# A change to a kernel

A Trainium2 kernel in raw Bass. Each change is traced through the code before it is run; then its result is given, and at the end why.

## The inputs

From the reference program:

~~~python
D_MODEL = 1024
BATCH = 1
SEQ = 256
DEPTH = 2
ATT_HEADS = 8
ATT_QK_DIM = 64
ATT_V_DIM = 2 * ATT_QK_DIM
ATT_QK_WIDTH = ATT_HEADS * 2 * ATT_QK_DIM
ATT_WIDTH = ATT_HEADS * ATT_V_DIM
ROPE_THETA = 10000.0
Q_BLOCK = 128
CONV_WIDTH = 1024
CONV_KERNEL = 31
DN_HEADS = 8
DN_HEAD_DIM = 128
DN_WIDTH = DN_HEADS * DN_HEAD_DIM
DN_SHORT_CONV = 4
DN_CHUNK = 64
N_BRANCHES = 3
RMS_EPS = 1e-6
LN_EPS = 1e-5
IN_WIDTHS = (ATT_QK_WIDTH, ATT_QK_WIDTH, ATT_WIDTH, ATT_WIDTH,
             2 * CONV_WIDTH, CONV_WIDTH,
             DN_WIDTH, DN_WIDTH, DN_WIDTH, DN_WIDTH, DN_HEADS, DN_HEADS,
             N_BRANCHES * D_MODEL)
IN_DIM = sum(IN_WIDTHS)
_first_inputs = first_inputs
_narrow_inputs = first_inputs
CTX_LEN = 256
GRID_W = 64
N_HEADS = 8
N_KV_HEADS = 2
KV_GROUP = N_HEADS // N_KV_HEADS
HEAD_DIM = 128
ATTN_WIDTH = N_HEADS * HEAD_DIM
KV_WIDTH = N_KV_HEADS * HEAD_DIM
ROPE_AXIS_DIM = HEAD_DIM // 2
HYENA_WIDTH = D_MODEL // 2
HYENA_PROJ = 3 * HYENA_WIDTH
def setup_inputs(seed=0):
    out = dict(first_inputs(seed))
    for name, value in second_inputs(seed + 1).items():
        if name != "x":
            out[name + "_2"] = value
    return out
def setup_inputs(seed=0):
    import zlib
    import numpy as np
    out = dict(_drawn_inputs(seed))
    spreads = {}
    factors = {'ctx_2': 5.777,
     'b_mod_2': 5.959,
     'norm_mix_2': 3.162,
     'q_norm_2': 8.0,
     'k_norm_2': 8.0,
     'conv_b_2': 8.0,
     'filt_b1_2': 3.381,
     'filt_b2_2': 4.342,
     'filt_freq_2': 6.013,
     'norm_ffn_2': 2.822}
    for name, (base, spread) in spreads.items():
        noise = np.random.default_rng([zlib.crc32(name.encode()), seed]).standard_normal(out[name].shape)
        drawn = base * np.exp(spread * noise) if base else spread * noise
        out[name] = jnp.asarray(drawn.astype(out[name].dtype))
    for name, factor in factors.items():
        out[name] = (out[name] * factor).astype(out[name].dtype)
    return out
~~~

## The kernel

This version passes the check below. Parts that the changes do not touch are left out, as marked.

~~~python
import math
import numpy as np
import concourse.bass as bass
from concourse import mybir
from contextlib import ExitStack
P = 128
D = 1024
KD = D // P
T = 256
NT = T // P
DEPTH = 2
HEADS = 8
# ... lines 13 to 23 left out
TWO_PI = 2.0 * math.pi
# ... lines 25 to 29 left out
MOD_COLS = 32
MOD_TILES = P // MOD_COLS
# ... lines 32 to 113 left out
    at, out = 0, {}
# ... lines 115 to 127 left out
EARLY_CZ = 4
# ... lines 129 to 133 left out
    out, at = {}, 0
# ... lines 135 to 140 left out
MOD_PARTS = [(0, 3), (3, 5), (5, 6)]
# ... lines 142 to 157 left out
    both = []
    for row, turn, out in zip(spread(rows, len(outs)), spread([None] + turns[:-1], len(outs)), outs):
        both += turn + row + [out]
    both = [x for x in both if x] + turns[-1:]
# ... lines 162 to 167 left out
    at, end = 0, gaps[0]
# ... lines 169 to 175 left out
    at = len(DELTA_START) + u * len(GAPS)
    return iter(delta_fill(l)[at:at + len(GAPS)])
def branch_gates(l):
    gates = [("d_out", l, i) for i in range(0, 2 * KD, 2)]
# ... lines 180 to 188 left out
def chunk_order():
# ... lines 190 to 209 left out
    for l in range(DEPTH):
# ... lines 211 to 224 left out
        for half in range(FF_PARTS[l]):
            add("gu", max(2, 2 * KF * half // FF_PARTS[l]), 2 * KF * (half + 1) // FF_PARTS[l])
            add("down", KD * half, KD * (half + 1))
# ... lines 228 to 230 left out
ORDER = chunk_order()
MOD_TURNS = [("modt", l, i) for l in range(DEPTH) for i in range(MODS)]
CHUNK = {x: j for j, x in enumerate(ORDER)}
DRAINED, count = {}, 0
# ... lines 235 to 242 stand in the diff
        return 2 * KD if i % 2 == 0 else 0
    if name == "v2":
        return 2 * KD if i == 0 else 0
    if name == "oh" and i % 2:
        return KH
    return {"down": KF // FF_PARTS[l], "mod": 4 * KD, "modt": 0}.get(name, KD)
def is_split(name, l, i):
    if name == "oa" and l == 0:
        return i % 2 == 0
    return name not in ("mod", "modt")
# ... lines 253 to 258 stand in the diff
    t = s = 0
    for j, (name, l, i) in enumerate(ORDER):
        n = n_tiles(name, l, i)
        last = j + {"v": 1, "v2": 3}.get(name, 0)
        stream += [last] * n
# ... lines 264 to 275 left out
    for t, m, place, reader, at, own in pieces:
        before = (t // TILES - RING + 1) * TILES
# ... lines 278 to 284 left out
PIECES = piece_table()
def held_steps():
    held = {}
    for l in range(DEPTH):
        parts = KD * FF_PARTS[l]
        groups = [[("d_out", l, i) for i in range(1, 2 * KD, 2)], [("w_out", l, m) for m in range(KD)],
                  [("oh", l, i) for i in range(2 * KD)], [("w_out2", l, m) for m in range(KD)],
# ... lines 292 to 298 stand in the diff
HELD = held_steps()
PIECE_OF = {piece[0]: piece for piece in PIECES}
N_TILES = sum(n_tiles(name, l, i) for name, l, i in ORDER)
N_LOADS = -(-N_TILES // (TILES * RING)) * RING
def build(nc, w_stream, params, fw4, pos, xT, ctxT, consts, out):
# ... lines 304 to 309 left out
    MUL, ADD, SUB, MAX = ALU.mult, ALU.add, ALU.subtract, ALU.max
    ctx = ExitStack()
    with ctx:
# ... lines 313 to 317 left out
        def sem(name):
            if name not in made:
                made[name] = ctx.enter_context(nc.semaphore(name))
            return made[name]
# ... lines 322 to 331 left out
        X = sb("X", KD, 2 * T)
        XL = typed("XL", START["X"], KD, 2 * T)
        H = sb("H", KD, 2 * T)
        HL = typed("HL", START["H"], KD, 2 * T)
        HH = sb("HH", KD, 2 * T, dt=F32R)
# ... lines 337 to 361 left out
        ps = ctx.enter_context(nc.psum_tensor("ps", [P, 4, 512], F32))
        ps_flat = ps[:, :, :].rearrange("p a b -> p (a b)")
        def C(name, at=0, n=None):
# ... lines 365 to 367 left out
        def PR(name, at=0, n=1):
            a = PARAM_AT[name] + at
            return prm[:, a:a + n]
# ... lines 371 to 381 left out
        DN = cut(big, 8432, 24, T)
        CV = X[:, :, T:2 * T]
        MG = H[:, :, T:2 * T]
        AT_S = cut(at_buf, 0, 2, 2 * T)
        AT_A = cut(at_buf, 1024, 2, 2 * T)
        AT_T = cut(at_buf, 2048, 2, 2 * T)
        CVH, CVL = HH[:, :, T:2 * T], XL[:, :, T:2 * T]
# ... lines 389 to 402 left out
        BETA, G, GC, NGC, BEG, B0, B1, B2 = (ba[:, j, :].rearrange("p (c h) -> p c h", c=NT) for j in range(8))
        EXA = ba[:, 8, 0:HEADS]
# ... lines 405 to 410 stand in the diff
        N_TOK = [2 * T, T]
        Q2_ = cut(big, 0, HEADS, 2 * T)
# ... lines 413 to 416 left out
        VX = cut(big, 10240, KH, 2 * T)
# ... lines 418 to 425 left out
        MG2L = [cut(big_r, at, KH, 2 * T)[:, m, :] for at in (4096, 8192) for m in range(KH)]
        MG2H = cut(big_r, 0, KD, 2 * T)
# ... lines 428 to 433 stand in the diff
        YFT = sq.rearrange("p (a b) -> p a b", a=4)
        ANGI = cut(at_buf, 0, T).bitcast(I32)
# ... lines 436 to 440 left out
        NORM_USER = {1: ("ag", 1, 0), 3: ("k2", 0, 0), 4: ("gu", 0, 0), 5: ("k2", 1, 0), 6: ("gu", 1, 0)}
        mix_norm = [3, 5]
        ffn_norm = [4, 6]
        HN_BASE1 = lambda l: 6 * l
# ... lines 445 to 449 left out
        DQ_N, DK_N, ATT_N, DO_N = (0, 1), (2, 3), 4, 5
# ... lines 451 to 454 left out
        DK_FIRST = 22
# ... lines 456 to 462 stand in the diff
        def in_place(i):
            return by_log(i) and i % 6 != ATT_N
        def x_done(i, m=KD - 1):
            name, l = {1: ("w_out", 0), 2: ("w_out", 1), 4: ("w_out2", 0), 5: ("down", 0), 6: ("w_out2", 1), 7: ("down", 1)}[i]
            return TAKE[name, l, m + (KD * (FF_PARTS[l] - 1) if name == "down" else 0)] + 1
# ... lines 468 to 488 left out
        def _(pool):
            links = [0]
            def link(ins):
                links[0] += 1
                ins.then_inc(sem("pool_link"), 1)
                pool.wait_ge(sem("pool_link"), links[0])
# ... lines 495 to 497 left out
            def ahead(j):
                while split[0] < len(PIECES) and PIECES[split[0]][4] <= HELD.get(j, j):
                    t, n, place, reader, step, who, count = PIECES[split[0]][:7]
                    split[0] += 1
                    if who:
                        continue
                    cols = slice(t % TILES * P, (t % TILES + n) * P)
                    slot = t // TILES % RING
                    pool.wait_ge(sem("high_ready"), split[0])
                    pool.tensor_tensor(ring_lo[:, slot, cols], ring[:, slot, cols],
                                       ring_hi[:, place * P:(place + n) * P].bitcast(F32), SUB).then_inc(sem(LOW_READY[0]), 1)
            def drained(name, l, i):
                ahead(CHUNK[name, l, i])
                pool.wait_ge(sem("drained"), DRAINED[name, l, i])
            def zero_conv_pad():
                pool.memset(U[:, :, 0:CONV_K - 1], 0.0).then_inc(sem("conv_pad"), 1)
            def conv_gate(l):
                for m in range(KD):
                    a, g = taken("ag", l, 2 * m), taken("ag", l, 2 * m + 1)
                    drained("ag", l, 2 * m + 1)
                    pool.tensor_tensor(U[:, m, CONV_K - 1:], take[:, a, 0:T], take[:, g, 0:T], MUL)\
                        .then_inc(sem("take_used"), 2)
            def times_z(name, l, m, branch, high, low):
                drained(name, l, m)
# ... lines 522 to 524 left out
                pool.tensor_tensor(low[:, m, :], branch[:, m, :], high[:, m, :].bitcast(F32), SUB).then_inc(sem("take_used"), 1)
            def merge(name, l, m, first):
                g, y = taken(name, l, 2 * m), taken(name, l, 2 * m + 1)
                drained(name, l, 2 * m + 1)
                if first:
                    pool.tensor_tensor(MG[:, m, :], take[:, g, 0:T], take[:, y, 0:T], MUL).then_inc(sem("take_used"), 2)
                else:
                    link(pool.tensor_tensor(take[:, y, 0:T], take[:, g, 0:T], take[:, y, 0:T], MUL))
                    pool.tensor_tensor(MG[:, m, :], MG[:, m, :], take[:, y, 0:T], ADD).then_inc(sem("take_used"), 2)
            def add_to_x(name, l, n, first=0):
                for m in range(KD):
                    drained(name, l, first + m)
                    pool.tensor_tensor(X[:, m, 0:n], X[:, m, 0:n], take[:, taken(name, l, first + m), 0:n], ADD)\
                        .then_inc(sem("take_used"), 1)
            for l in range(DEPTH):
# ... lines 540 to 543 left out
                if l == 0:
                    pool.wait_ge(sem("lam_dots"), 1)
# ... lines 546 to 552 stand in the diff
                ahead(CHUNK["az", l, 2])
                pool.wait_ge(sem("hn_done"), HN_BASE1(l) + ATT_N + 1)
                for m in range(KD):
                    times_z("az", l, m, QK, AOH, AOL)
                for m in range(KD):
                    merge("a_out", l, m, False)
                for m in range(KD):
                    y = taken("d_out", l, 2 * m + 1)
                    drained("d_out", l, 2 * m + 1)
                    link(pool.tensor_tensor(take[:, y, 0:T], DGATE[:, m, :], take[:, y, 0:T], MUL))
                    pool.tensor_tensor(MG[:, m, :], MG[:, m, :], take[:, y, 0:T], ADD).then_inc(sem("take_used"), 1)
# ... lines 564 to 567 left out
            for l in range(DEPTH):
                n = N_TOK[l]
                for h in range(HEADS if l == DEPTH - 1 else 0):
# ... lines 571 to 574 left out
                    pool.tensor_tensor(A2L[:, h, :], Q2_[:, h, 0:T], A2H[:, h, :].bitcast(F32), SUB).then_inc(sem("a2_low"), 1)
                for m in range(KD):
                    g, y = taken("oa", l, 2 * m), taken("oa", l, 2 * m + 1)
                    drained("oa", l, 2 * m + 1)
                    pool.tensor_tensor(MG2[m][:, 0:n], take[:, g, 0:n], take[:, y, 0:n], MUL).then_inc(sem("take_used"), 2)
                for m in range(KD):
                    g, y = taken("oh", l, 2 * m), taken("oh", l, 2 * m + 1)
                    drained("oh", l, 2 * m + 1)
                    link(pool.tensor_tensor(take[:, y, 0:n], take[:, g, 0:n], take[:, y, 0:n], MUL))
                    pool.tensor_tensor(MG2[m][:, 0:n], MG2[m][:, 0:n], take[:, y, 0:n], ADD).then_inc(sem("take_used"), 2)
                add_to_x("w_out2", l, n)
                per = KF // FF_PARTS[l]
                for part in range(FF_PARTS[l]):
                    for i in range(per):
                        j = 2 * (part * per + i) + 1
                        drained("gu", l, j)
                        pool.tensor_tensor(AF[l][:, i, :], AF[l][:, i, :], take[:, taken("gu", l, j), 0:n], MUL)\
# ... lines 592 to 594 left out
        def _(act):
            split = [0]
            def ahead(j):
                while split[0] < len(PIECES) and PIECES[split[0]][4] <= HELD.get(j, j):
                    t, n, place, reader, step, who, count = PIECES[split[0]][:7]
                    split[0] += 1
                    cols = slice(t % TILES * P, (t % TILES + n) * P)
                    slot = t // TILES % RING
                    act.wait_ge(sem(f"weights{slot}"), 16 * (t // TILES // RING + 1))
                    if reader is not None:
                        act.wait_ge(sem("chunk_ready"), reader + 1)
                    act.activation(ring_hi[:, place * P:(place + n) * P], ring[:, slot, cols], ACT.Copy)\
                        .then_inc(sem("high_ready"), 1)
# ... lines 608 to 611 left out
            def drain(j, dst, func=ACT.Copy, n=T):
                act.activation(dst, ready(j)[:, 0:n], func).then_inc(sem("drained"), 1)
            def to_take(name, l, i, func=ACT.Copy, n=T):
# ... lines 615 to 618 left out
                drain(CHUNK[name, l, i], take[:, q % 4, 0:n], func, n)
            def drain_fill(items):
                for name, l, i in items:
                    if name == "mod":
                        k = MODS * l + i
                        if k >= 2:
                            act.wait_ge(sem("drained"), DRAINED[MOD_TURNS[k - 2]])
                        act.activation(mod_rows[:, i % 2, :], ready(CHUNK[name, l, i]), ACT.Copy).then_inc(sem("drained"), 1)
                    elif name == "modt":
                        drain(CHUNK[name, l, i], mod[:, l, 4 * i:4 * i + 4, :].rearrange("p a b -> p (a b)"), n=8)
                    elif name == "dz":
# ... lines 630 to 641 stand in the diff
                if 12 * l + j >= 2:
                    act.wait_ge(sem("hconv"), 12 * l + j - 1)
                s0 = (j % 2) * 2
                act.activation(hraw[:, s0:s0 + ns, 1:T + 1],
                               ready(CHUNK["hy2", l, j])[:, 0:n].rearrange("p (s t) -> p s t", s=ns), ACT.Copy)\
                    .then_inc(sem("drained"), 1)
# ... lines 648 to 650 left out
            def inverse_root(dst, sums, eps, scale, done):
                roots[0] += 1
                act.activation(dst, sums, ACT.Ln, bias=eps, scale=scale).then_inc(sem("log_root"), 1)
                act.wait_ge(sem("log_root"), roots[0])
                act.activation(dst, dst, ACT.Exp, scale=-0.5).then_inc(sem(done), 1)
# ... lines 656 to 680 left out
            def modulate(i, l, which):
                n = N_NORM[i]
                act.wait_ge(sem("mod_done"), len(MOD_PARTS) * l + which + 1)
# ... lines 684 to 697 left out
                    .then_inc(sem("hn_sq"), 1)
# ... lines 699 to 703 left out
                    act.wait_ge(sem("hn_done"), i)
# ... lines 705 to 710 left out
                    act.activation(hn[:, 0:cols], ps_flat[:, 0:cols], ACT.Sqrt, bias=eps6, scale=scale).then_inc(sem("hn_rms"), 1)
            def filter_sin(l, k):
                act.wait_ge(sem("f_arg"), 3 * l + k + 1)
                act.activation(HQ[0:64, :], RR[0:64, 0, :], ACT.Sin).then_inc(sem("f_sin"), 1)
            def filter_spectrum(l):
                act.wait_ge(sem("kf_ready"), l + 1)
                act.activation(KFT, ps[:, :, :], ACT.Copy).then_inc(sem("kf_done"), 1)
# ... lines 718 to 756 left out
            def delta(l, u):
                i = 4 * l + u
                gaps = unit_gaps(l, u)
                def fill():
                    drain_fill(whole(next(gaps)))
# ... lines 762 to 782 left out
                act.activation(DN[:, 2 * u:2 * u + 2, :], ps[:, 3, :].rearrange("p (a b) -> p a b", a=2), ACT.Copy).then_inc(sem("d_out"), 1)
# ... lines 784 to 792 left out
            for l in range(DEPTH):
# ... lines 794 to 826 left out
                        act.activation(MGQ, DN[:, 0:8, :], ACT.Square).then_inc(sem("hn_sq"), 2)
                    if j == 18:
                        act.wait_ge(sem("dn_silu"), 24 * l + 16)
                        act.activation(sq.rearrange("p (a b) -> p a b", a=8), DN[:, 8:16, :], ACT.Square).then_inc(sem("hn_sq"), 2)
# ... lines 831 to 837 left out
                act.activation(EXA, PR("dn_a_log", l * HEADS, HEADS), ACT.Exp).then_inc(sem("exp_a"), 1)
                row, turn = mods(l, "gates")
                drain_fill([("cz", l, 0), ("cz", l, 1)])
# ... lines 841 to 844 left out
                for m in range(KD):
                    if m == KD // 2:
                        drain_fill([("cz", l, 2)])
                    act.activation(CV[:, m, :], CV[:, m, :], ACT.Silu, bias=PR("conv_ln_b", l * KD + m),
                                   scale=PR("conv_ln_w", l * KD + m)).then_inc(sem("ln_silu"), 1)
                drain_fill([turn, ("cz", l, 3)])
# ... lines 851 to 869 left out
                act.wait_ge(sem("d_out"), 4 * (l + 1))
                if l == DEPTH - 1:
                    act.dma_start(W4[0:64, :], fw4[0]).then_inc(sem("w4_loaded"), 16)
                hn_square(DN[:, 0:8, :])
                gates = branch_gates(l)
                drain_fill(gates[:1])
# ... lines 876 to 902 stand in the diff
                        if k == KD // 2:
                            drain_fill(norm_mods(1, "after"))
# ... lines 905 to 924 left out
            def gated(name, l, i, m, which):
# ... lines 926 to 932 left out
                ins.then_inc(sem("drained"), 1)
            for l in range(DEPTH):
# ... lines 935 to 937 left out
                for j in range(2):
                    drain(CHUNK["k2", l, j], K2_[:, j, :], n=2 * T)
                drain_fill(norm_mods(mix_norm[l], "turns"))
                act.wait_ge(sem("drained"), DRAINED["k2", l, 1])
# ... lines 942 to 947 left out
                        act.wait_ge(sem("drained"), DRAINED["q2", l, j])
# ... lines 949 to 983 left out
                for i in range(2 * KD):
                    drain_fill([("oh", l, i)])
# ... lines 986 to 995 left out
                def hidden_high(i):
                    act.wait_ge(sem("take_used"), TAKE["gu", l, 2 * i + 1] + 1)
                    act.activation(AFH[l][:, i % per, :], AF[l][:, i % per, :], ACT.Copy).then_inc(sem("af_high"), 1)
                for i in range(KF):
                    drain(CHUNK["gu", l, 2 * i], AF[l][:, i % per, :], ACT.Silu, n)
# ... lines 1001 to 1009 left out
                    if i % per == per - 1:
                        hidden_high(i)
                        act.wait_ge(sem("mod_done"), len(MOD_PARTS) * (l + 1))
# ... lines 1013 to 1020 left out
        def _(dve):
            links = [0]
            def link(ins):
# ... lines 1024 to 1030 stand in the diff
                c3 = TWO_PI - c1 - c2
# ... lines 1032 to 1044 stand in the diff
                if i == 0:
                    dve.wait_ge(sem("loaded"), 32)
                    dve.wait_ge(sem("first_tables"), 16)
                dve.wait_ge(sem("norm_rms"), i + 1)
                for k in range(KD):
                    dve.scalar_tensor_tensor((H if dst is None else dst)[:, k, 0:n], X[:, k, 0:n], PR(gain, at + k),
# ... lines 1051 to 1056 left out
            def low_part(i, k):
                n = N_NORM[i]
                dve.wait_ge(sem("h_high"), KD * SPLIT_NORMS.index(i) + k + 1)
                dve.tensor_tensor(HL[:, k, 0:n], H[:, k, 0:n], HH[:, k, 0:n].bitcast(F32), SUB).then_inc(sem("norm_h"), 1)
# ... lines 1061 to 1075 left out
            def norm_over(i, l, which):
                n = N_NORM[i]
                norm_sum(i)
                dve.wait_ge(sem("mod_done"), len(MOD_PARTS) * l + which + 1)
# ... lines 1080 to 1095 left out
            def head_norm(i, dst, gain, pieces=1, first=0):
                a, b = dst.shape[1] // pieces, dst.shape[2]
                dve.wait_ge(sem("hn_rms"), i + 1)
                for q in range(pieces):
                    if q:
                        yield
                    r = (ps_flat if in_place(i) else hn)[:, first + q * a * b:first + (q + 1) * a * b]
                    d = dst[:, q * a:(q + 1) * a, :]
                    if not by_log(i):
                        link(dve.reciprocal(r, r))
                    ins = dve.scalar_tensor_tensor(d, d, gain, r.rearrange("p (a b) -> p a b", a=a), MUL, MUL)
                ins.then_inc(sem("hn_done"), 1)
            def all_of(pieces):
                for piece in pieces:
                    pass
# ... lines 1111 to 1141 left out
            def attention_scores(l, it):
# ... lines 1143 to 1146 left out
                if i >= 2:
                    dve.wait_ge(sem("att_weights"), i - 1)
                s = AT_S[:, i % 2, :].rearrange("p (m k) -> p m k", m=2)[:, :, 0:e]
                mask = C("causal1", P, P) if b == 0 else C("causal1")
                dve.scalar_tensor_tensor(s, ps[:, 0:2, 0:e], QK_S,
                                         rep(mask, 2), MUL, ADD).then_inc(sem("att_masked"), 1)
                dve.wait_ge(sem("att_masked"), i + 1)
                dve.tensor_reduce(at_m[:, i % 2, :], s, AX.X, MAX, negate=True).then_inc(sem("att_max"), 1)
            def attention_weights(l, it):
# ... lines 1156 to 1158 left out
                if i >= 2:
                    dve.wait_ge(sem("att_turn"), i - 1)
# ... lines 1161 to 1168 stand in the diff
                dve.wait_ge(sem("att_o"), i + 1)
# ... lines 1170 to 1175 stand in the diff
                dve.wait_ge(sem("ba_ready"), l + 1)
                link(dve.tensor_tensor(B0, BA[:, :, HEADS:], rep(PR("dn_dt_bias", l * HEADS, HEADS), NT), ADD))
                dve.scalar_tensor_tensor(B1, B0, -1.0, B0, MUL, MAX).then_inc(sem("abs_a"), 1)
            def delta_log(l):
                dve.wait_ge(sem("ln_abs"), l + 1)
                link(dve.tensor_scalar(GC, B1, 1.0, None, ADD))
                link(dve.tensor_scalar(NGC, GC, -1.0, None, ADD))
# ... lines 1183 to 1205 left out
            def pre_decay(l, u):
                dve.wait_ge(sem("d_ug"), 4 * l + u + 1)
                dve.tensor_tensor(q4(DTS[u % 2]), q4(ps[:, 0, :]), rep(C("later"), 4), ADD).then_inc(sem("d_dt"), 1)
# ... lines 1209 to 1305 left out
            dve.tensor_reduce(lam[:, 0:4], lqp.rearrange("p (a d) -> p a d", a=4), AX.X, ADD).then_inc(sem("lam_dots"), 1)
# ... lines 1307 to 1313 left out
            def rope(i, qk, cos, sin):
# ... lines 1315 to 1321 left out
                dve.tensor_tensor(qk, cut(at_buf, 0, 2, T), turned, ADD).then_inc(sem("rope"), 1)
            split = [0]
            def ahead(j):
                while split[0] < len(PIECES) and PIECES[split[0]][4] <= HELD.get(j, j):
                    t, n, place, reader, step, who, count = PIECES[split[0]][:7]
                    split[0] += 1
                    if not who:
                        continue
                    cols = slice(t % TILES * P, (t % TILES + n) * P)
                    slot = t // TILES % RING
                    dve.wait_ge(sem("high_ready"), split[0])
                    dve.tensor_tensor(ring_lo[:, slot, cols], ring[:, slot, cols],
                                      ring_hi[:, place * P:(place + n) * P].bitcast(F32), SUB).then_inc(sem(LOW_READY[1]), 1)
            def modulation(l, part):
                first, end = (x * KD for x in MOD_PARTS[part])
                dve.wait_ge(sem("drained"), DRAINED["modt", l, end * P // 512 - 1])
                bias = PR("b_mod", l * N_MOD * KD + first, end - first)
                ins = dve.tensor_tensor(mod[:, l, first:end, :], mod[:, l, first:end, :], wide(bias, 2), ADD)
                if part < 2:
                    link(ins)
# ... lines 1342 to 1355 stand in the diff
                for half in range(2):
                    ins = dve.tensor_tensor(VTK[:, 2 * half:2 * half + 2, :], ps[:, 2 * half:2 * half + 2, :],
                                            DECAY.rearrange("p (a b) -> p a b", a=NT), MUL)
                ins.then_inc(sem("h4_done"), 1)
            for l in range(DEPTH):
# ... lines 1361 to 1367 left out
                last = conv31(l, KD - 2)
                for t in range(CONV_EARLY):
                    next(last)
                for j in range(0, 24, 2):
# ... lines 1372 to 1384 left out
                    if j == LN_MEAN:
                        dve.wait_ge(sem("ln_mean"), l + 1)
                        dve.scalar_tensor_tensor(CV, rep(ps[:, 0, 0:T], KD), -1.0 / D, CV, MUL, ADD).then_inc(sem("ln_centered"), 1)
                dve.wait_ge(sem("tables"), 32)
                half_norm(l, DK_N, 0, 8, 1.0)
                dve.wait_ge(sem("ln_rms"), l + 1)
# ... lines 1391 to 1399 stand in the diff
                        attention_out(l, it - LAG - 1)
                    if it == 0:
                        delta_log(l)
                    if it == GATES_AT + 1:
                        delta_decay(l)
                    if it == 16:
# ... lines 1406 to 1423 stand in the diff
                        filter_decay(0)
                    dve.wait_ge(sem("mg_high"), KD * l + m + 1)
                    dve.tensor_tensor(MGL[:, m, :], MG[:, m, :], MGH[:, m, :].bitcast(F32), SUB).then_inc(sem("mg_low"), 1)
# ... lines 1427 to 1444 left out
            def hyena_conv(l, j):
                n, ns = N_TOK[l], N_SEQ[l]
                dve.wait_ge(sem("drained"), DRAINED["hy2", l, j])
                s0 = (j % 2) * 2
                dst = (X0, X1, VX)[j // 4][:, j % 4, 0:n].rearrange("p (s t) -> p s t", s=ns)
# ... lines 1450 to 1462 left out
            for l in range(DEPTH):
# ... lines 1464 to 1493 left out
                for s in range(ns):
# ... lines 1495 to 1513 left out
                    dve.tensor_tensor(X0L[:, :, s * T:(s + 1) * T], X0P, high.bitcast(F32), SUB).then_inc(sem("hyena"), 1)
                for m in range(KD):
                    if l == DEPTH - 1:
                        ahead(CHUNK["oh", l, 2 * m + 1])
                    dve.wait_ge(sem("mg2_high"), KD * l + m + 1)
                    dve.tensor_tensor(MG2L[m][:, 0:n], MG2[m][:, 0:n], MG2H[:, m, 0:n].bitcast(F32), SUB).then_inc(sem("mg2_low"), 1)
                norm_over(ffn_norm[l], l, 1)
                if l == 1:
                    modulation(1, 2)
# ... lines 1523 to 1529 stand in the diff
                    ahead(CHUNK["gu", l, 2 * i + 1])
                    dve.wait_ge(sem("af_high"), KF * l + i + 1)
                    dve.tensor_tensor(AFL[l][:, c, :], AF[l][:, c, :], AFH[l][:, c, :].bitcast(F32), SUB).then_inc(sem("af_low"), 1)
            for m in range(KD):
                ahead(CHUNK["down", DEPTH - 1, m])
            norm(7, "norm_final", 0)
        @block.tensor
        def _(pe):
# ... lines 1538 to 1557 left out
            def bank_free(j):
                if j >= 4:
# ... lines 1560 to 1562 left out
                    else:
                        pe.wait_ge(sem("drained"), DRAINED[name, l, i])
# ... lines 1565 to 1571 left out
            def chunk_parts(name, l, i, k, rhs, n, arrived=None):
# ... lines 1573 to 1576 left out
                for c in range(k):
# ... lines 1578 to 1583 left out
                    elif name == "mod":
                        part = slice(c % MOD_TILES * MOD_COLS, (c % MOD_TILES + 1) * MOD_COLS)
# ... lines 1586 to 1594 left out
            def turn_rows(l, i):
# ... lines 1596 to 1599 left out
                pe.wait_ge(sem("drained"), DRAINED["mod", l, i])
# ... lines 1601 to 1612 left out
            def fill(items):
                for item in items:
                    if item[0] == "part":
                        if not started:
                            started.append(parts_by_name(*item[1]))
                        next(started[0])
                    elif item[0] == "modt":
                        turn_rows(*item[1:])
                    else:
                        for chunk_of in started or [parts_by_name(*item)]:
                            for part in chunk_of:
                                pass
                        started.clear()
            def parts_by_name(name, l, i):
                if name == "mod":
                    return chunk_parts(name, l, i, KD, None, 512)
                n = N_TOK[l] if name in ("hy2", "oa", "oh") else T
                if i % 2 == 0 or name in ("cz", "az", "dz", "hy2"):
                    return chunk_parts(name, l, i, KD, parts_of(HH, HL, n), n)
                if name in ("c_out", "a_out", "d_out"):
                    z, src = {"c_out": ("cz", parts_of(CVH, CVL, T)), "a_out": ("az", parts_of(AOH, AOL, T)),
                              "d_out": ("dz", parts_of(DNH, DNL, T))}[name]
# ... lines 1635 to 1640 stand in the diff
                if name == "oh":
                    return chunk_parts(name, l, i, KH, parts_of(X0H, X0L, n), n)
# ... lines 1643 to 1645 left out
            def filter_step(l, step):
                if step < 3:
                    if step == 0:
                        lhsT, rhs = PR("filt_w1", l * 64, 64)[0:33], C("zT")[0:33]
                        if l == 0:
                            pe.wait_ge(sem("hn_done"), HN_BASE1(1) + DO_N + 1)
                        else:
                            pe.wait_ge(sem("norm_rms"), ffn_norm[0] + 1)
                    else:
                        lhsT, rhs = PR(f"filt_w{step + 1}", l * 64, 64)[0:64], HQ[0:64, :]
                        pe.wait_ge(sem("f_sin"), 3 * l + step)
                    pe.matmul(ps[0:64, 1, 0:T], lhsT, rhs, start=True, stop=True).then_inc(sem("f_ready"), 1)
                elif step == 3:
                    pe.wait_ge(sem("f_sin"), 3 * l + 3)
                    pe.wait_ge(sem("w4_loaded"), 16 * (l + 1))
                    for half in range(2):
                        for tt in range(NT):
                            ins = pe.matmul(ps[:, 2 * half + tt, :], HQ[0:64, tt * P:(tt + 1) * P],
                                            W4[0:64, half * HY:(half + 1) * HY], start=True, stop=True)
                    ins.then_inc(sem("h4_ready"), 1)
                else:
                    pe.wait_ge(sem("h4_done"), l + 1)
                    for ft in range(4):
                        for q in range(4):
                            table = C("dft_fwd") if q < 2 else DFT_BWD
                            ins = pe.matmul(ps[:, ft, :], table[:, (q % 2) * N_FFT + ft * P:(q % 2) * N_FFT + (ft + 1) * P], VTK[:, q, :], start=q == 0, stop=q == 3)
                    ins.then_inc(sem("kf_ready"), 1)
# ... lines 1673 to 1682 left out
            def head_norm(i, cols, squares=sq.rearrange("p (a b) -> p a b", b=T)):
                pe.wait_ge(sem("hn_sq"), i + 1)
                for b in range(cols // 512):
                    ins = pe.matmul(ps[:, b, :], ones, squares[:, 2 * b:2 * b + 2, :], start=True, stop=True)
                ins.then_inc(sem("hn_ss"), 1)
# ... lines 1688 to 1703 left out
            def attention_scores(l, it):
                i = 2 * HEADS * l + it
                h, b = it // 2, it % 2
                e = P * (b + 1)
                if i >= 1:
                    pe.wait_ge(sem("att_masked"), i)
                for m in range(2):
                    r = slice(m * QK_DIM, (m + 1) * QK_DIM)
                    ins = pe.matmul(ps[:, m, 0:e], QK[r, h, b * P:(b + 1) * P], QK[r, HEADS + h, 0:e],
                                    start=True, stop=True)
                ins.then_inc(sem("att_scores"), 1)
            def attention_turn(l, it):
                i = 2 * HEADS * l + it
                pe.wait_ge(sem("att_weights"), i + 1)
# ... lines 1718 to 1732 left out
            def half_norm(l, norms, half, squares):
                i = HN_BASE1(l) + norms[half]
                pe.wait_ge(sem("hn_sq"), HN_BASE1(l) + norms[1] + 1)
                if half or norms is DK_N:
                    pe.wait_ge(sem("hn_done"), i)
# ... lines 1738 to 1740 left out
            def delta_gates(l):
# ... lines 1742 to 1750 left out
                pe.wait_ge(sem("hn_done"), HN_BASE1(l) + DK_N[1] + 1)
# ... lines 1752 to 1771 left out
            def delta_pre(l, u, step):
                i = 4 * l + u
                dst = ps[:, 0 if u else step, :]
# ... lines 1775 to 1777 left out
                        pe.wait_ge(sem("hn_rms"), HN_BASE1(l) + ATT_N + 1)
# ... lines 1779 to 1830 left out
                            pe.wait_ge(sem("d_out"), i)
# ... lines 1832 to 1877 left out
            for l in range(DEPTH):
# ... lines 1879 to 1892 left out
                        pe.wait_ge(sem("drained"), DRAINED["qk", l, 15])
# ... lines 1894 to 1930 left out
                fill(delta_fill(l)[0])
                for step in range(4):
                    delta_pre(l, 0, step)
                fill(delta_fill(l)[1])
                delta_turn(l, 0)
                for u in range(UNITS):
                    delta(l, u)
# ... lines 1938 to 1948 stand in the diff
            fill(norm_mods(2, "turns"))
            norm(3)
# ... lines 1951 to 1975 left out
            for l in range(DEPTH):
# ... lines 1977 to 1982 left out
                for j in range(8):
# ... lines 1984 to 1986 left out
                    if j == 5:
                        pe.wait_ge(sem("hn_rms"), i + 1)
# ... lines 1989 to 1994 left out
                        pe.wait_ge(sem("hn_rms"), i + 2)
# ... lines 1996 to 1999 left out
                        pe.wait_ge(sem("hn_done"), i + (1 if jj == 0 else 2 if jj < 3 else 3))
                        if jj == 0:
                            pe.wait_ge(sem("hn_rms"), i + 3)
# ... lines 2003 to 2064 left out
def lay_out(inp):
# ... lines 2066 to 2075 left out
    rest = {(name, l): tiles_of(a[key][l]) for name, key in names.items() for l in range(DEPTH)}
# ... lines 2077 to 2104 left out
    at = 0
# ... lines 2106 to 2174 left out
~~~

## The check

Each version is built for the chip and then run in the instruction-level simulator with its race detector on. The run must end, and the outputs must be finite and agree with the reference within bounds. A version can fail by a data race, a semaphore race, a deadlock, NaN or inf, wrong values, a read of memory that it has not written, or a refusal by the build. The simulator fills memory that was never written with NaN and refuses most reads of bytes that still belong to an earlier tile. The race detector takes semaphore waits and drains, with what follows from them, as order. Queue order serves between TensorE's matmuls and transposes, except in the row-tile case below; on another engine it does not order a compute instruction's write after an earlier compute instruction's read, whatever the distance. It also counts as data races, when nothing orders them, two engines on one PSUM bank and 32-partition quadrant, reads included; two matmuls from different row tiles of one tiling mode into one bank and quadrant; and two Pool instructions in which different Q7 cores both read or both write the same 16 partitions, the cores being counted from each operand's start partition. A wait on an engine's compute instruction covers its earlier compute instructions. Most reads of SBUF or PSUM bytes last written under another tensor's name are refused, padding included.

## Change 1, to the kernel above

~~~diff
--- before.py
+++ after.py
@@ -235,8 +235,8 @@
 for x in ORDER:
     count += x[0] != "dn"
     DRAINED[x] = count
-TAKEN = [x for x in ORDER if x[0] in ("ag", "cz", "c_out", "az", "a_out", "w_out", "oa", "oh", "w_out2", "down")
-         or (x[0] in ("gu", "d_out") and x[2] % 2)]
+TAKEN = [x for x in ORDER if x[0] in ("ag", "c_out", "az", "a_out", "w_out", "oa", "oh", "w_out2", "down")
+         or (x[0] in ("gu", "d_out") and x[2] % 2) or (x[0] == "cz" and x[2] >= EARLY_CZ)]
 TAKE = {x: q for q, x in enumerate(TAKEN)}
 def n_tiles(name, l, i):
     if name == "v":
@@ -253,6 +253,8 @@
 def vector_splits(name, l, i):
     if name == "d_out":
         return i % 2 and i > 1
+    if name == "w_out" and i == 0:
+        return True
     return l == DEPTH - 1 and (name in ("w_out2", "down") or (name == "oh" and i >= 3))
 def piece_table():
     ends, readers, pieces, stream = [], [], [], []
@@ -292,7 +294,7 @@
                   [("down", l, i) for i in range(parts - KD, parts)]]
         for group in groups:
             last = CHUNK[group[-1]]
-            need = [piece[4] for piece in PIECES if piece[8] <= last]
+            need = [piece[4] for piece in PIECES if piece[8] <= last + (group[0][0] == "d_out")]
             start = max([CHUNK[group[-3]]] + need)
             held.update({j: start for j in range(start, last + 1)})
     return held
@@ -405,6 +407,8 @@
         BA = ps[:, 3, 256:288].rearrange("p (c n) -> p c n", c=NT)
         BA_ROWS, BA_T = ps[0:16, 3, 0:T], rstd[0:16, 0:T]
         GCS = ps[:, 3, 288:304].rearrange("p (c h) -> p c h", c=NT)
+        EARLY_Z = [ps[:, 2, 0:T], ps[:, 2, T:2 * T]]
+        AT_W = ps[:, 2, T:2 * T]
         GATES_AT = 1
         QK_S = QK_DIM ** -0.5
         DN_S = P ** -0.5
@@ -428,6 +432,7 @@
         W4 = cut(at_buf, 0, 2 * HY)
         HQ = cut(at_buf, 1024, T)
         RR = cut(at_buf, 1280, 3, T)
+        F_ARG, F_TURNS, F_REST = ps[0:64, 2, 0:T], ps[0:64, 2, T:2 * T], ps[0:64, 3, 0:T]
         KFT = cut(cst, 0, 4, HY)
         PROD = cut(at_buf, 0, 2, HY)
         VFT = hn[:, :].rearrange("p (a b) -> p a b", a=4)
@@ -456,7 +461,7 @@
         LAST_SILU = 16
         MGQ = H[:, :, T:2 * T]
         ROPES_AFTER = [[0], [1], [2], [3, 4]]
-        FILTER_1 = [0, 2, 4, 6, 7]
+        FILTER_1 = [6, 12, 3, 9, 13]
         FILTER_2 = [0, 1, 2, 3, 4]
         def by_log(i):
             return i < HN_BASE2[0]
@@ -546,7 +551,7 @@
                     pool.memset(sc[:, :, 2:MOD_COLS], 0.0).then_inc(sem("c_pad"), 1)
                 ahead(CHUNK["cz", l, 3])
                 pool.wait_ge(sem("ln_silu"), KD * (l + 1))
-                for m in range(KD):
+                for m in range(EARLY_CZ, KD):
                     times_z("cz", l, m, CV, CVH, CVL)
                 for m in range(KD):
                     merge("c_out", l, m, True)
@@ -630,12 +635,21 @@
                         drain(CHUNK[name, l, i], CV[:, i, :], ACT.Silu)
                     elif name == "d_out" and i % 2 == 0:
                         drain(CHUNK[name, l, i], DGATE[:, i // 2, :], ACT.Sigmoid)
+                    elif name == "cz" and i < EARLY_CZ:
+                        early_z(l, i)
                     elif name in ("cz", "az"):
                         to_take(name, l, i, ACT.Silu)
                     elif name == "hy2":
                         hyena_in(l, i)
                     else:
                         to_take(name, l, i, ACT.Copy if i % 2 else ACT.Sigmoid, N_TOK[l] if name in ("oa", "oh") else T)
+            def early_z(l, i):
+                ahead(CHUNK["cz", l, i])
+                if i < 2:
+                    act.wait_ge(sem("hn_done"), HN_BASE1(l) + DK_N[1] + 1)
+                else:
+                    act.wait_ge(sem("cz_parts"), EARLY_CZ * l + i - 1)
+                drain(CHUNK["cz", l, i], EARLY_Z[i % 2], ACT.Silu)
             def hyena_in(l, j):
                 n, ns = N_TOK[l], N_SEQ[l]
                 ahead(CHUNK["hy2", l, j])
@@ -876,27 +890,35 @@
                 hn_root(HN_BASE1(l) + DO_N, 2048, 1.0 / P)
                 drain_fill(gates[1:6])
                 for m in range(KD):
-                    act.wait_ge(sem("dn_whole"), KD * l + m + 1)
+                    if m < KD - 1:
+                        act.wait_ge(sem("dn_whole"), (KD - 1) * l + m + 1)
+                    else:
+                        act.wait_ge(sem("hn_done"), HN_BASE1(l) + DO_N + 1)
                     act.activation(DNH[:, m, :], DN[:, m, :], ACT.Copy).then_inc(sem("dn_high"), 1)
                     if m == KD // 2 - 1:
                         drain_fill(gates[6:7])
+                if l == DEPTH - 1:
+                    filter_sin(0, 0)
                 drain_fill(gates[7:])
                 if l == DEPTH - 1:
-                    act.wait_ge(sem("hn_done"), HN_BASE1(l) + DO_N + 1)
                     act.dma_start(hn[:, :], consts[:, N_KEPT:]).then_inc(sem("filter_tables"), 16)
                 def merged_high(m):
                     act.wait_ge(sem("take_used"), TAKE["d_out", l, 2 * m + 1] + 1)
                     act.activation(MGH[:, m, :], MG[:, m, :], ACT.Copy).then_inc(sem("mg_high"), 1)
                 for m in range(KD):
+                    if l == DEPTH - 1 and m in (0, 3):
+                        ahead(CHUNK["d_out", l, 2 * m + 1])
+                        filter_sin(0, 1 if m == 0 else 2)
+                    if l == DEPTH - 1 and m == KD - 1:
+                        merged_high(m - 1)
+                        ahead(CHUNK["d_out", l, 2 * m + 1])
+                        filter_spectrum(0)
                     drain_fill([("d_out", l, 2 * m + 1)])
-                    if m:
+                    if 0 < m < KD - 1 or m and l < DEPTH - 1:
                         merged_high(m - 1)
-                    if l == DEPTH - 1 and m + 1 in FILTER_1[1:4]:
-                        filter_sin(0, FILTER_1.index(m + 1) - 1)
                 merged_high(KD - 1)
                 if l == DEPTH - 1:
                     act.dma_start(X[:, :, T:2 * T], ctxT).then_inc(sem("ctx_loaded"), 16)
-                    filter_spectrum(0)
                 updates(l + 1, lambda m: to_take("w_out", l, m))
                 if l == 0:
                     for k in range(KD):
@@ -1024,7 +1046,8 @@
                 links[0] += 1
                 ins.then_inc(sem("dve_link"), 1)
                 dve.wait_ge(sem("dve_link"), links[0])
-            def within_pi(dst, arg, n, tmp, shift=0.0):
+            def within_pi(dst, arg, n, tmp, shift=0.0, rest=None):
+                rest = dst if rest is None else rest
                 magic = 1.5 * 2.0 ** 23
                 c1 = 6.28125
                 c2 = math.floor((TWO_PI - c1) * 2.0 ** 22) / 2.0 ** 22
@@ -1032,13 +1055,13 @@
                 link(dve.tensor_scalar(tmp, arg, 1.0 / TWO_PI, shift / TWO_PI, MUL, ADD))
                 link(dve.tensor_scalar(tmp, tmp, magic, None, ADD))
                 link(dve.tensor_scalar(tmp, tmp, -magic, None, ADD))
-                link(dve.scalar_tensor_tensor(dst, tmp, -c1, arg, MUL, ADD))
-                link(dve.scalar_tensor_tensor(dst, tmp, -c2, dst, MUL, ADD))
-                link(dve.scalar_tensor_tensor(dst, tmp, -c3, dst, MUL, ADD))
+                link(dve.scalar_tensor_tensor(rest, tmp, -c1, arg, MUL, ADD))
+                link(dve.scalar_tensor_tensor(rest, tmp, -c2, rest, MUL, ADD))
+                link(dve.scalar_tensor_tensor(rest, tmp, -c3, rest, MUL, ADD))
                 if shift:
-                    link(dve.tensor_scalar(dst, dst, shift, None, ADD))
+                    link(dve.tensor_scalar(rest, rest, shift, None, ADD))
                 lim = 3.1415925
-                return dve.tensor_scalar(dst, dst, lim, -lim, ALU.min, MAX)
+                return dve.tensor_scalar(dst, rest, lim, -lim, ALU.min, MAX)
             def norm(i, gain, at, dst=None):
                 n = N_NORM[i]
                 norm_sum(i)
@@ -1161,8 +1184,8 @@
                 r = at_l[:, i % 2, :]
                 link(dve.reciprocal(r, r))
                 link(dve.tensor_scalar(r[:, 1:2], r[:, 1:2], lam[:, 4 + l:5 + l], None, MUL))
-                link(dve.tensor_scalar(AT_A[:, i % 2, 0:e], AT_S[:, i % 2, 0:e], r[:, 0:1], None, MUL))
-                dve.scalar_tensor_tensor(AT_A[:, i % 2, 0:e], AT_S[:, i % 2, T:T + e], r[:, 1:2], AT_A[:, i % 2, 0:e], MUL, ADD)\
+                link(dve.tensor_scalar(AT_W[:, 0:e], AT_S[:, i % 2, 0:e], r[:, 0:1], None, MUL))
+                dve.scalar_tensor_tensor(AT_A[:, i % 2, 0:e], AT_S[:, i % 2, T:T + e], r[:, 1:2], AT_W[:, 0:e], MUL, ADD)\
                     .then_inc(sem("att_weights"), 1)
             def attention_out(l, it):
                 i = 2 * HEADS * l + it
@@ -1170,6 +1193,14 @@
                 dve.tensor_copy(QK[:, it // 2, (it % 2) * P:(it % 2 + 1) * P], ps[:, 3, 0:P]).then_inc(sem("att_out"), 1)
             def half_norm(l, norms, half, rows, gain):
                 all_of(head_norm(HN_BASE1(l) + norms[half], DN[:, rows + 4 * half:rows + 4 * half + 4, :], gain, 1, 1024))
+            def early_z(l, m):
+                z = EARLY_Z[m % 2]
+                dve.wait_ge(sem("ln_silu"), KD * l + m + 1)
+                dve.wait_ge(sem("drained"), DRAINED["cz", l, m])
+                dve.tensor_tensor(CVH[:, m, :], CV[:, m, :], z, MUL).then_inc(sem("cz_high"), 1)
+                dve.wait_ge(sem("cz_high"), EARLY_CZ * l + m + 1)
+                link(dve.tensor_tensor(z, CV[:, m, :], z, MUL))
+                dve.tensor_tensor(CVL[:, m, :], z, CVH[:, m, :].bitcast(F32), SUB).then_inc(sem("cz_parts"), 1)
             def delta_gates(l):
                 dve.wait_ge(sem("ba_rows"), l + 1)
                 dve.tensor_copy(BA_T, BA_ROWS).then_inc(sem("ba_copied"), 1)
@@ -1342,14 +1373,13 @@
                     gain = PR(("norm_mix", "norm_ffn")[part], l * KD, KD)
                     ins = dve.scalar_tensor_tensor(gains[:, part, :, :], mod[:, l, first + KD:first + 2 * KD, :], 1.0, wide(gain, 2), ADD, MUL)
                 ins.then_inc(sem("mod_done"), 1)
-            def filters(l):
-                for k in range(3):
-                    if l == 0:
-                        ahead(CHUNK["d_out", DEPTH - 1, 2 * FILTER_1[k] + 1])
-                    dve.wait_ge(sem("f_ready"), 3 * l + k + 1)
-                    link(dve.tensor_scalar(RR[0:64, 1, :], ps[0:64, 1, 0:T], PR("filt_b", 3 * l + k)[0:64],
-                                           PR("filt_freq", 3 * l + k)[0:64], ADD, MUL))
-                    within_pi(RR[0:64, 0, :], RR[0:64, 1, :], T, RR[0:64, 2, :]).then_inc(sem("f_arg"), 1)
+            def filter_argument(l, k):
+                if l == 0:
+                    ahead(CHUNK["d_out", DEPTH - 1, FILTER_1[k]])
+                dve.wait_ge(sem("f_ready"), 3 * l + k + 1)
+                link(dve.tensor_scalar(F_ARG, ps[0:64, 1, 0:T], PR("filt_b", 3 * l + k)[0:64],
+                                       PR("filt_freq", 3 * l + k)[0:64], ADD, MUL))
+                within_pi(RR[0:64, 0, :], F_ARG, T, F_TURNS, 0.0, F_REST).then_inc(sem("f_arg"), 1)
             def filter_decay(l):
                 dve.wait_ge(sem("h4_ready"), l + 1)
                 dve.wait_ge(sem("filter_tables"), 16 * (l + 1))
@@ -1391,9 +1421,14 @@
                 dve.tensor_tensor(CV, CV, rep(ps[:, 1, 0:T], KD), MUL).then_inc(sem("ln_normed"), 1)
                 half_norm(l, DK_N, 1, 8, 1.0)
                 delta_gates(l)
+                early_z(l, 0)
+                early_z(l, 1)
                 for it in range(ATT_STEPS + LAG + 1):
                     if it < ATT_STEPS:
                         attention_scores(l, it)
+                    if it == 0:
+                        early_z(l, 2)
+                        early_z(l, 3)
                     if 1 <= it <= ATT_STEPS:
                         attention_weights(l, it - 1)
                     if it > LAG:
@@ -1406,18 +1441,24 @@
                         diagonals(l, 0)
                 for u in range(UNITS):
                     delta(l, u)
-                all_of(head_norm(HN_BASE1(l) + DO_N, DN[:, 0:8, :], PR("dn_norm_w", l)))
                 dve.wait_ge(sem("drained"), DRAINED["dz", l, KD - 1])
-                dve.wait_ge(sem("hn_done"), HN_BASE1(l) + DO_N + 1)
+                dve.wait_ge(sem("hn_sq"), HN_BASE1(l) + DO_N + 1)
+                dve.tensor_tensor(DN[:, 0:8, :], DN[:, 0:8, :], CV, MUL).then_inc(sem("dn_times_z"), 1)
+                dve.wait_ge(sem("dn_times_z"), l + 1)
+                dve.wait_ge(sem("hn_rms"), HN_BASE1(l) + DO_N + 1)
                 for m in range(KD):
-                    dve.tensor_tensor(DN[:, m, :], DN[:, m, :], CV[:, m, :], MUL).then_inc(sem("dn_whole"), 1)
+                    dve.scalar_tensor_tensor(DN[:, m, :], DN[:, m, :], PR("dn_norm_w", l), ps_flat[:, m * T:(m + 1) * T], MUL, MUL)\
+                        .then_inc(sem("dn_whole" if m < KD - 1 else "hn_done"), 1)
+                if l == DEPTH - 1:
+                    for part in range(len(MOD_PARTS)):
+                        modulation(0, part)
+                    filter_argument(0, 0)
                 for m in range(KD):
                     dve.wait_ge(sem("dn_high"), KD * l + m + 1)
                     dve.tensor_tensor(DNL[:, m, :], DN[:, m, :], DNH[:, m, :].bitcast(F32), SUB).then_inc(sem("dn_ready"), 1)
                 if l == DEPTH - 1:
-                    for part in range(len(MOD_PARTS)):
-                        modulation(0, part)
-                    filters(0)
+                    filter_argument(0, 1)
+                    filter_argument(0, 2)
                 for m in range(KD):
                     ahead(CHUNK["d_out", l, min(2 * m + 3, 2 * KD - 1)])
                     if l == DEPTH - 1 and m == KD - 2:
@@ -1523,7 +1564,8 @@
                 if l == 0:
                     dve.wait_ge(sem("norm_h"), KD * (mix_norm[0] + 1))
                     modulation(1, 0)
-                    filters(1)
+                    for k in range(3):
+                        filter_argument(1, k)
                     filter_decay(1)
                 for i in range(KF):
                     c = i % (KF // FF_PARTS[l])
@@ -1635,6 +1677,8 @@
                     def multiplied(c):
                         if z == "dz":
                             pe.wait_ge(sem("dn_ready"), KD * l + c + 1)
+                        elif z == "cz" and c < EARLY_CZ:
+                            pe.wait_ge(sem("cz_parts"), EARLY_CZ * l + c + 1)
                         else:
                             pe.wait_ge(sem("take_used"), TAKE[z, l, c] + 1)
                     return chunk_parts(name, l, i, KD, src, T, multiplied if i == 1 else None)
@@ -1938,11 +1982,10 @@
                 gates = branch_gates(l)
                 fill(gates[:1])
                 head_norm(HN_BASE1(l) + DO_N, 2048)
-                fill(gates[1:])
-                for m in range(KD):
-                    fill([("d_out", l, 2 * m + 1)])
-                    if l == DEPTH - 1 and m in FILTER_1:
-                        filter_step(0, FILTER_1.index(m))
+                for x in gates[1:] + [("d_out", l, i) for i in range(1, 2 * KD, 2)]:
+                    fill([x])
+                    if l == DEPTH - 1 and x[0] == "d_out" and x[2] in FILTER_1:
+                        filter_step(0, FILTER_1.index(x[2]))
                 for m in range(KD):
                     chunk("w_out", l, m, KD, parts_of(MGH, MGL, T), T, low_ready("mg_low", KD * l) if m == 0 else None)
                 norm(l + 1)
~~~

### Trace

1. Hunks in order.
 - `TAKEN` loses cz 0–3, which renumbers the `take` slots and `take_used`.
 - `vector_splits` gains w_out 0. `held_steps` widens `need` for the d_out group.
 - `EARLY_Z` is the two halves of PSUM bank 2, and `AT_W` is its upper half.
 - `F_ARG` and `F_TURNS` are the halves of bank 2 (64 partitions), and `F_REST` is bank 3.
 - `FILTER_1` becomes d_out indices.
 - Pool's `times_z("cz")` starts at m=4.
 - ScalarE gains `early_z`, which drains cz 0–3 into bank 2, and the sines and spectrum move.
 - `dn_whole` drops to 7 increments per layer, and the eighth goes to `hn_done`.
 - `within_pi` gains `rest`. `attention_weights` uses `AT_W`.
 - VectorE gains `early_z` with `cz_high` and `cz_parts`. `filters` splits into `filter_argument`.
 - The DN normalisation multiplies by CV first.
 - PE waits `cz_parts` for c<4 and interleaves the filter steps.

2. `TAKEN` and Pool. cz 0–3 leave both `to_take` and `times_z`, and the printed `TAKE[...]` thresholds are recomputed from the same list. PE's `multiplied` uses `cz_parts` at `EARLY_CZ * l + c + 1`, that is 1..4 for l=0 and 5..8 for l=1. VectorE increments `cz_parts` once per m, four per layer. The counts agree.

3. `held_steps`, w_out 0. All three `ahead` loops use the same `PIECES` and `HELD`. The rest of the table is left out, so nothing is concluded there.

4. `early_z` on m=0 and m=1, l=0. ScalarE runs `drain_fill([("cz", l, 0), ("cz", l, 1)])`. Both wait on `hn_done` past DK_N[1], then write columns 0:256 and 256:512 of bank 2. Does cz 1's write meet VectorE's work on cz 0? VectorE's `early_z(l, 0)` first waits `sem("ln_silu"), KD * l + m + 1`, i.e. 1. The activation that gives it comes after both drains on ScalarE, and a wait on a compute instruction covers its engine's earlier compute instructions. That pair is ordered.

5. `early_z` on m=2. ScalarE's loop reaches `if m == KD // 2: drain_fill([("cz", l, 2)])` after four SiLUs. The gate is `act.wait_ge(sem("cz_parts"), EARLY_CZ * l + i - 1)`, so for i=2 and l=0 the value is 1. `cz_parts` reaches 1 at the end of VectorE's `early_z(0, 0)`. ScalarE then writes `EARLY_Z[0]`, bank 2, columns 0:256, all four quadrants.

6. What is VectorE doing at that point? Its next call is `early_z(l, 1)`. This reads `EARLY_Z[1]` in `tensor_tensor(CVH[:, m, :], CV[:, m, :], z, MUL)`, writes it in `link(dve.tensor_tensor(z, CV[:, m, :], z, MUL))`, and reads it again for CVL. All three touch bank 2, columns 256:512, in the same four quadrants. Columns are disjoint but the bank is shared. The Trainium skill's PSUM page states that ScalarE and VectorE accesses to one bank and quadrant collide even at disjoint columns, reads or writes.

7. Does any line order the two? `early_z(0, 1)` waits `ln_silu` ≥ 2, `drained` ≥ DRAINED["cz",0,1], and its own `cz_high` ≥ 2. All of those increments precede the cz 2 drain on ScalarE. In the other direction, ScalarE needs `cz_parts` = 1, not 2, so it does not wait for `early_z(0, 1)`. The intervening `ahead` waits concern weights and chunk readiness, not this VectorE work. The SiLUs for m=0..3 need only `ln_normed`-side work, earlier on VectorE. The pair is unordered.

8. m=3. ScalarE waits `cz_parts` ≥ 2, which `early_z(0, 1)` gives, then writes `EARLY_Z[1]`. VectorE's `early_z(0, 2)` waits `ln_silu` ≥ 3 and the drain of cz 2, and works in `EARLY_Z[0]`, again bank 2. Neither side waits for the other, so a second unordered pair of the same kind exists. The wait protects the half being reused, not the bank. For l=1 the values are 5 and 6 and the same pairs recur.

9. `AT_W`. Weights step 0 writes bank 2 after `early_z(l, 3)` on the same engine, and that call waited for cz 3's drain, so ScalarE is finished there. Which bank `attention_turn` writes is left out, so this stays unjudged.

10. `within_pi` in the filter. `scalar_tensor_tensor(rest, tmp, -c1, arg, MUL, ADD)` gets `tmp` = `F_TURNS` and `arg` = `F_ARG`, both PSUM. The next two read `tmp` and `rest`, also both PSUM. The PSUM page says a VectorE instruction may take only one tensor input from PSUM, and that the second is read as zeros without an error. On the chip this would spoil the sine argument. Whether the builder refuses it or the simulator models it is not shown.

11. Filter sequence. Step 0 follows d_out 6 and waits `hn_done` past DO_N, now given by VectorE's last DN product. Step 1 follows d_out 12. It waits `f_sin` 1, which ScalarE issues after `gates[6:7]` and before draining `gates[7:]`. Sine 1 needs step 1, already issued. Step 2 follows d_out 3, and sine 2 comes before the drain of d_out 7. Step 3 follows d_out 9 and needs `f_sin` 3. Step 4 follows d_out 13 and needs `h4_done`, from `filter_decay` at m=6. That needs `mg_high` through m=5, which ScalarE gives before `filter_spectrum`. No cycle shows in the printed lines.

12. DN normalisation. `dn_times_z` overwrites DN after `hn_sq` shows the squares read. The products take DN from SBUF and `ps_flat` from PSUM, a single PSUM input. ScalarE's `DNH` waits are 1..7 then 8..14 on `dn_whole`, and `hn_done` for m=7. The DMA into `hn` lost its explicit wait, but the m=7 copy on ScalarE carries the same one. The counts hold.

13. Weighing. The bank 2 overlap between ScalarE's drain of cz 2 and VectorE's `early_z(l, 1)` follows wholly from printed waits, occurs in layer 0, and has no ordering on any schedule. The two-PSUM-input operations come later in the run and would be met first only if the build rejects them, which no shown line says. The forecast is a PSUM bank conflict reported as a data race.

Verdict before the run: it fails with a data race (chance of passing: 6 in 100).

### Result

The version was refused by the build.

~~~text
AssertionError: scalar_tensor_tensor: in0 and in1 cannot both be in PSUM; an instruction reads at most one non-scalar input from PSUM (copy one to SBUF first)
  line 1042, in build: @block.vector
  line 1455, in _: filter_argument(0, 0)
  line 1382, in filter_argument: within_pi(RR[0:64, 0, :], F_ARG, T, F_TURNS, 0.0, F_REST).then_inc(sem("f_arg"), 1)
  line 1058, in within_pi: link(dve.scalar_tensor_tensor(rest, tmp, -c1, arg, MUL, ADD))
~~~

## Trying a fix

Step 10 found it: at line 1058 `tmp` and `arg`, passed as `F_TURNS` and `F_ARG`, are the message's in0 and in1. `F_TURNS` must leave PSUM, since the later products pair it with `F_REST`. Steps 6 to 8 also hold, so bank 2 needs whole-bank waits.

~~~diff
--- before.py
+++ after.py
@@ -433,5 +433,5 @@
         HQ = cut(at_buf, 1024, T)
         RR = cut(at_buf, 1280, 3, T)
-        F_ARG, F_TURNS, F_REST = ps[0:64, 2, 0:T], ps[0:64, 2, T:2 * T], ps[0:64, 3, 0:T]
+        F_ARG, F_TURNS, F_REST = ps[0:64, 2, 0:T], RR[0:64, 2, :], ps[0:64, 3, 0:T]
         KFT = cut(cst, 0, 4, HY)
         PROD = cut(at_buf, 0, 2, HY)
@@ -649,5 +649,5 @@
                     act.wait_ge(sem("hn_done"), HN_BASE1(l) + DK_N[1] + 1)
                 else:
-                    act.wait_ge(sem("cz_parts"), EARLY_CZ * l + i - 1)
+                    act.wait_ge(sem("cz_parts"), EARLY_CZ * l + 2)
                 drain(CHUNK["cz", l, i], EARLY_Z[i % 2], ACT.Silu)
             def hyena_in(l, j):
@@ -1197,5 +1197,5 @@
                 z = EARLY_Z[m % 2]
                 dve.wait_ge(sem("ln_silu"), KD * l + m + 1)
-                dve.wait_ge(sem("drained"), DRAINED["cz", l, m])
+                dve.wait_ge(sem("drained"), DRAINED["cz", l, m | 1])
                 dve.tensor_tensor(CVH[:, m, :], CV[:, m, :], z, MUL).then_inc(sem("cz_high"), 1)
                 dve.wait_ge(sem("cz_high"), EARLY_CZ * l + m + 1)
~~~

Each filter product now takes one PSUM input. ScalarE drains cz 2 and 3 only after VectorE's second `early_z`, and the third waits for both drains; the fourth already needed cz 3, so no cycle is added. The open risk is `AT_W`: if `attention_turn` likely writes bank 2, its transposes or their copies may race with the next weights. The earlier `modulation` calls could also stall on a left-out gate, so failure is somewhat likelier. Chance of passing: 36 in 100.

The patched version failed with a data race.

~~~text
PsumBankConflict: PSUM bank conflict (core 0): DVE WRITE(ps) and the earlier PE WRITE(ps) both use PSUM bank 6, partitions 0-31, and nothing orders them: the earlier instruction is PE instruction #1784 and engine DVE is only synchronized with PE instructions through #1759. Two engines may not access one 2048-byte PSUM bank within the same 32-partition quadrant at the same time, reads included and whether or not their bytes overlap (here partitions 0-127 on PE and 0-127 on DVE): the bank is one single-ported RAM per partition and the hardware does not arbitrate. On trn2 the NEFF runs to completion and NRT reports TRAINIUM_NC_ERROR_TYPE_PSUM_COLLISION (NRT_EXEC_COMPLETED_WITH_ERR, code 1004), a colliding read can return corrupted data and a colliding Activation or DVE write is mostly dropped; measured for every pairing of a PE write, an Activation read or write and a DVE read or write in one block, clean across quadrants and across banks. Order the two with a semaphore wait, or put them on different banks. (neuron-cc's scheduler fences such pairs, in a pass concourse does not run; Tile
~~~

### A second try, on top of the first

The build refusal is gone; a second fault, which it hid and step 9 left unjudged, now shows. The text is cut and names no line. Bank 6 is likely `ps` bank 2, behind four chunk banks. In the printed lines VectorE writes it in `early_z`, `AT_W` and the filter. In `attention_weights`, `AT_W` is written under `att_turn` at least i - 1, which covers turns 0 to i - 2 only. PE's turn i - 1 starts once `att_weights` reaches i, so it can run beside weights i; the gap from #1759 to #1784 fits a turn not yet covered. That turn likely writes bank 2. Waiting for one more turn would still leave the unprinted reader of its result unordered. The two `AT_W` lines are the fault: their partial product returns to `AT_A`, whose slot the existing wait already protects.

~~~diff
--- before.py
+++ after.py
@@ -409,5 +409,4 @@
         GCS = ps[:, 3, 288:304].rearrange("p (c h) -> p c h", c=NT)
         EARLY_Z = [ps[:, 2, 0:T], ps[:, 2, T:2 * T]]
-        AT_W = ps[:, 2, T:2 * T]
         GATES_AT = 1
         QK_S = QK_DIM ** -0.5
@@ -1185,6 +1184,6 @@
                 link(dve.reciprocal(r, r))
                 link(dve.tensor_scalar(r[:, 1:2], r[:, 1:2], lam[:, 4 + l:5 + l], None, MUL))
-                link(dve.tensor_scalar(AT_W[:, 0:e], AT_S[:, i % 2, 0:e], r[:, 0:1], None, MUL))
-                dve.scalar_tensor_tensor(AT_A[:, i % 2, 0:e], AT_S[:, i % 2, T:T + e], r[:, 1:2], AT_W[:, 0:e], MUL, ADD)\
+                link(dve.tensor_scalar(AT_A[:, i % 2, 0:e], AT_S[:, i % 2, 0:e], r[:, 0:1], None, MUL))
+                dve.scalar_tensor_tensor(AT_A[:, i % 2, 0:e], AT_S[:, i % 2, T:T + e], r[:, 1:2], AT_A[:, i % 2, 0:e], MUL, ADD)\
                     .then_inc(sem("att_weights"), 1)
             def attention_out(l, it):
~~~

Weights steps no longer touch PSUM, so no transpose in bank 2 can meet them, and the restored lines use the buffer and waits of the passing version. No count changes. `early_z` keeps bank 2 before the first turn, which needs `att_weights`. What remains is the later part of the run: the filter scratch in banks 2 and 3, the earlier `modulation` calls and the widened hold groups, none of which has run yet. On balance a pass is somewhat likelier. Chance of passing: 62 in 100.

The patched version passed the check.

The pass bears out the `AT_W` reading, though that `attention_turn` writes bank 2 is a guess at left-out lines. The second try's claim that a wait for one more turn would leave a reader unordered is a guess too: that reader and the increment of `att_turn` are left out. The patch cures the faults for the check and gives up the PSUM scratch of the weights and of `F_TURNS`; no run tested the `early_z` waits alone, and the version was not run on a chip. "`F_TURNS` must leave PSUM" is too strong: moving `F_ARG` and the first two `rest` results to SBUF also leaves one PSUM input each.

## Why change 1 failed

The rule that decides is the builder's, and the Trainium skill's PSUM page gives the same limit: a VectorE instruction takes at most one tensor input from PSUM. Before the change every tensor input of the three reductions was a row of `RR`, in SBUF. The second fault falls under the check's bank rule: two engines on one bank and quadrant need an order. The weights' partial product had been in `AT_A`, in SBUF.

On a chip. The build refuses this version, so no program exists and nothing reaches a chip.

The trace in hindsight. Step 13 went wrong. Step 10 had found the exact instruction and all three operand pairs, then left it with "Whether the builder refuses it or the simulator models it is not shown". Step 13 put it behind the bank 2 overlap because it comes "later in the run". It did allow that a refusal by the build would be met first, but dropped that case because no printed line says that the build refuses. The check builds the whole kernel first, and a refusal by the build is one of its listed failures, so an operand pair that the build refuses comes ahead of any race.

Steps 5 to 8 argue the bank 2 overlap from printed waits, but no run tested it alone. Step 7 has a slip: `cz_high` is VectorE's own increment and does not precede the cz 2 drain on ScalarE, though the argument does not rest on it. In the patched version ScalarE waits for `EARLY_CZ * l + 2`, and VectorE for `DRAINED["cz", l, m | 1]`, so drains and products alternate in pairs.

Step 9 rightly left `AT_W` unjudged, and the second try's pass points to it. The printed wait in `attention_weights`, `att_turn` at least i - 1, already showed that it does not cover the turn just before; the bank of that turn and the increment of `att_turn` are in left-out lines.

To carry over. When a change moves VectorE scratch into PSUM, check each two-tensor instruction for two PSUM inputs, through every helper argument. Rank such an operand fault above any race, because the build comes before the run. Then check that every other engine's use of that bank in the same 32-partition quadrants is ordered against the scratch: a wait that protects an SBUF slot need not protect the bank.
